# A change to a kernel

A Trainium2 kernel in raw Bass. Each change is traced through the code before it is run; then its result is given, and at the end why.

## The inputs

From the reference program:

~~~python
D_MODEL = 1024
BATCH = 1
SEQ = 1024
DEPTH = 1
PLE_DIM = 256
D_MIX = D_MODEL
GLA_WIDTH = D_MIX // 2
GDN_WIDTH = D_MIX - GLA_WIDTH
GLA_HEADS = 4
GLA_DV = GLA_WIDTH // GLA_HEADS
GLA_DK = GLA_DV // 2
GLA_GATE_RANK = 16
GLA_GATE_NORM = 16.0
GDN_HEADS = 4
GDN_DK = GDN_WIDTH // GDN_HEADS
GDN_DV = GDN_WIDTH // GDN_HEADS
GDN_QKV = 2 * GDN_HEADS * GDN_DK + GDN_HEADS * GDN_DV
CONV_WIDTH = 4
CHUNK = 64
N_EXPERTS = 32
TOP_K = 4
D_FF = D_MODEL
SWIGLU_LIMIT = 7.0
SWIGLU_ALPHA = 1.702
MOE_BLOCK = 128
EPS = 1e-6
IN_SPLITS = (GLA_HEADS * GLA_DK, GLA_HEADS * GLA_DK, GLA_WIDTH, GLA_WIDTH, GLA_GATE_RANK,
             GDN_QKV, GDN_WIDTH, GDN_HEADS, GDN_HEADS)
D_IN = 2 * GLA_HEADS * GLA_DK + 2 * GLA_WIDTH + GLA_GATE_RANK + GDN_QKV + GDN_WIDTH + 2 * GDN_HEADS
kernel_name = 'hybrid_gla_gdn_moe_ple_block'
_drawn_inputs = setup_inputs
def setup_inputs(seed: int = 0) -> dict:
    key = jax.random.key(seed)
    ks = jax.random.split(key, 24)
    f32 = jnp.float32
    def nrm(k, shape, scale):
        return jax.random.normal(k, shape, f32) * scale
    def gain(k, shape):
        return 1.0 + 0.02 * jax.random.normal(k, shape, f32)
    dt = jnp.exp(jax.random.uniform(ks[9], (DEPTH, GDN_HEADS), f32, math.log(1e-3), math.log(1e-1)))
    return {
        'x': nrm(ks[0], (BATCH, SEQ, D_MODEL), 1.0),
        'p': nrm(ks[1], (DEPTH, BATCH, SEQ, PLE_DIM), 1.0),
        'g_mix': gain(ks[2], (DEPTH, D_MODEL)),
        'w_in': nrm(ks[3], (DEPTH, D_MODEL, D_IN), D_MODEL ** -0.5),
        'w_gla_gate': nrm(ks[4], (DEPTH, GLA_GATE_RANK, GLA_HEADS * GLA_DK), GLA_GATE_RANK ** -0.5),
        'b_gla_gate': nrm(ks[5], (DEPTH, GLA_HEADS * GLA_DK), 0.1),
        'g_gla_out': gain(ks[6], (DEPTH, GLA_DV)),
        'w_conv': nrm(ks[7], (DEPTH, CONV_WIDTH, GDN_QKV), CONV_WIDTH ** -0.5),
        'gdn_a_log': jnp.log(jax.random.uniform(ks[8], (DEPTH, GDN_HEADS), f32, 1.0, 16.0)),
        'gdn_dt_bias': dt + jnp.log(-jnp.expm1(-dt)),
        'g_gdn_out': gain(ks[10], (DEPTH, GDN_DV)),
        'w_out': nrm(ks[11], (DEPTH, D_MIX, D_MODEL), D_MIX ** -0.5),
        'g_moe': gain(ks[12], (DEPTH, D_MODEL)),
        'w_router': nrm(ks[13], (DEPTH, D_MODEL, N_EXPERTS), D_MODEL ** -0.5),
        'b_router': nrm(ks[14], (DEPTH, N_EXPERTS), 0.01),
        'w_gate_up': nrm(ks[15], (DEPTH, N_EXPERTS, D_MODEL, 2 * D_FF), D_MODEL ** -0.5),
        'b_gate_up': nrm(ks[16], (DEPTH, N_EXPERTS, 2 * D_FF), 0.01),
        'w_down': nrm(ks[17], (DEPTH, N_EXPERTS, D_FF, D_MODEL), D_FF ** -0.5),
        'b_down': nrm(ks[18], (DEPTH, N_EXPERTS, D_MODEL), 0.01),
        'g_ple_in': gain(ks[19], (DEPTH, D_MODEL)),
        'w_ple_gate': nrm(ks[20], (DEPTH, D_MODEL, D_MODEL), D_MODEL ** -0.5),
        'w_ple_proj': nrm(ks[21], (DEPTH, PLE_DIM, D_MODEL), PLE_DIM ** -0.5),
        'g_ple_post': gain(ks[22], (DEPTH, D_MODEL)),
        'g_final': gain(ks[23], (D_MODEL,)),
    }
def setup_inputs(seed=0):
    import zlib
    import numpy as np
    out = dict(_drawn_inputs(seed))
    spreads = {}
    factors = {'b_gate_up': 8.0,
     'b_down': 8.0,
     'g_ple_in': 21.683,
     'g_ple_post': 21.101,
     'g_final': 8.476}
    for name, (base, spread) in spreads.items():
        noise = np.random.default_rng([zlib.crc32(name.encode()), seed]).standard_normal(out[name].shape)
        drawn = base * np.exp(spread * noise) if base else spread * noise
        out[name] = jnp.asarray(drawn.astype(out[name].dtype))
    for name, factor in factors.items():
        out[name] = (out[name] * factor).astype(out[name].dtype)
    return out
~~~

## The kernel

This version passes the check below. Parts that the changes do not touch are left out, as marked.

~~~python
from contextlib import ExitStack, contextmanager
import numpy as np
import concourse.bass as bass
from concourse import mybir
F32 = mybir.dt.float32
F32R = mybir.dt.float32r
BF16 = mybir.dt.bfloat16
I32 = mybir.dt.int32
U32 = mybir.dt.uint32
ALU = mybir.AluOpType
ACT = mybir.ActivationFunctionType
AX = mybir.AxisListType
P = 128
T, D = 1024, 1024
NT, KT = T // P, D // P
# ... lines 16 to 18 left out
GK = 64
PLE = 256
E, TOPK, FF = 32, 4, 1024
EPS = 1e-6
HALF = 512
C_GQK, C_GV, C_GR, C_GLR, C_QKV, C_DZ, C_DAB = 0, 512, 1024, 1536, 1552, 3088, 3600
NQKV = 12
TAPS = 4
CAP = 192
ROUNDS = -(-T // CAP)
Y_FIRST, Y_ROUND = (E + 1) * CAP, E * CAP
PASSES = ((192, 2), (182, 1), (174, 1), (168, 1), (158, 1), (152, 2), (146, 3), (142, 2), (134, 6), (128, 3), (124, 2),
          (120, 2), (116, 2), (112, 2), (108, 2))
NARROW = sum(ranks for columns, ranks in PASSES if columns > P)
SQ = 32
QUARTERS = P // SQ
PIECE = D // QUARTERS
BLOCKS, BLOCKS_NARROW = CAP // SQ, P // SQ
LEVELS = 6
K_ID, K_TRI, K_CHUNK, K_HALF, K_STRICT, K_ONES, K_LEVEL = 0, 128, 256, 384, 640, 768, 896
K_IOTA = K_LEVEL + LEVELS * P
K_TOK = K_IOTA + CAP
K_E = K_TOK + 2 * NT
K_SPARE = K_E + E
K_BLOCK = K_SPARE + E
K_QUARTER = K_BLOCK + P // 32
K_FOLD = K_QUARTER + 1
K_END = K_FOLD + P
R_MIX, R_PLE, R_BG, R_GLA, R_GDN, R_CONV = 0, 8, 16, 18, 19, 20
R_END = R_CONV + TAPS * NQKV
def constants():
# ... lines 50 to 59 left out
    for l in range(LEVELS):
        m = 1 << l
        block = (i[:, None] // (2 * m)) == (i[None, :] // (2 * m))
# ... lines 63 to 76 left out
    def sem(name):
        sems.append(nc.alloc_semaphore(name=f"{stage}_{name}"))
        return sems[-1]
# ... lines 80 to 84 left out
Y, GN, BETA, BN, EBN, KDS, BKE, SP, AB = range(9)
def keep_running(pe, bank, source, times):
    for _ in range(times):
        pe.matmul(bank, source[:, 0:P], source[:, P:P + HALF], start=True, stop=True)
def project(nc, g, sem):
# ... lines 90 to 96 left out
    with ExitStack() as ph:
        def sb(name, shape, dt=F32):
            return ph.enter_context(nc.sbuf_tensor(name, shape, dt))
# ... lines 100 to 103 left out
        across = sb("project_across", [P, 2, HALF])
# ... lines 105 to 107 left out
        ps = ph.enter_context(nc.psum_tensor("project_psum", [P, 8, HALF], F32))
# ... lines 109 to 112 left out
        turned, n_hi_done, norm_ready, par_turned, par_ready = (sem(n) for n in ("x_turned", "norm_hi", "norm_ready", "par_turned", "par_ready"))
# ... lines 114 to 124 left out
        ident = g.k[:, K_ID:K_ID + P]
# ... lines 126 to 135 left out
        rows = [work[:, i, 0:HALF] for i in range(2)]
# ... lines 137 to 140 left out
        block = ph.enter_context(nc.Block())
        @block.sync
        def _(sp):
# ... lines 144 to 175 left out
        def _(pool):
            pool.memset(g.gqkT[:, 0, 0:P + HALF], 0.0).then_inc(blank, 1)
            for n, u in enumerate(BACK):
                i, h = UNITS[u]
                kind, j = KINDS[i]
                if kind == "gv":
                    pool.wait_ge(gv_kept, n + 1)
                    dst = g.gv_dram
                else:
                    pool.wait_ge(gate_kept, n - 2 * NH + 1)
                    dst = g.gates_dram[0 if kind == "gr" else 1]
                with nc.allow_non_contiguous_dma(reason="the 128 columns of one head"):
                    pool.dma_start(dst.rearrange("(t p) d -> p t d", p=P)[:, 4 * h:4 * h + 4, j * P:(j + 1) * P],
                                   rows[n % 2].rearrange("p (t c) -> p t c", t=4)).then_inc(rows_out[n % 2], 16)
            for s in rows_out:
                pool.wait_ge(s, 16 * len(BACK) // 2)
        @block.tensor
        def _(pe):
# ... lines 194 to 280 left out
        def _(act):
# ... lines 282 to 366 left out
            for u, (i, h) in enumerate(UNITS):
# ... lines 368 to 371 left out
                if kind == "gqk":
                    act.activation(g.gqkT[:, j, cols], src, ACT.Copy,
                                   scale=GK ** -0.5 if j < 2 else 1.0).then_inc(emptied, 1)
# ... lines 375 to 417 left out
        def _(dve):
# ... lines 419 to 428 left out
            def scale(t):
# ... lines 430 to 530 left out
def w_in_pieces(w_in):
    first = {"gqk": C_GQK, "qkv": C_QKV, "gv": C_GV, "gr": C_GR, "dz": C_DZ}
# ... lines 533 to 535 left out
    return np.ascontiguousarray(np.concatenate(cols, axis=1).reshape(KT, P, -1, P).transpose(2, 1, 0, 3).reshape(-1, P, D))
def gla(nc, g, sem):
    STEPS = [("diag", p) for p in range(2)] + [(l, p) for l in range(LEVELS) for p in range(2)]
    with ExitStack() as ph:
        def sb(name, shape, dt=F32):
            return ph.enter_context(nc.sbuf_tensor(name, shape, dt))
# ... lines 542 to 549 left out
        S = sb("gla_states", [P, 2, NC, P])
# ... lines 551 to 554 left out
        ps = ph.enter_context(nc.psum_tensor("gla_psum", [P, 8, HALF], F32))
# ... lines 556 to 563 left out
        ident = g.k[:, K_ID:K_ID + P]
        block = ph.enter_context(nc.Block())
# ... lines 566 to 575 left out
        def _(sp):
            sp.dma_start(g.gv[:], g.gv_dram.rearrange("(t p) d -> p t d", p=P)).then_inc(gv_in, 16)
            for t in range(NT):
                if t >= 2:
                    sp.wait_ge(normed, NH * (t - 1))
                sp.dma_start(gate[:, t % 2, :], g.gates_dram[0].rearrange("(t p) d -> t p d", p=P)[t]).then_inc(gate_in[t % 2], 16)
        @block.gpsimd
        def _(pool):
            def k_distance(n):
                level, p = STEPS[n]
                if n >= 4:
                    pool.wait_ge(q_done, n - 3)
                    pool.wait_ge(k_done, n - 3)
                pool.tensor_tensor(halves(dist[:, n % 2, :], level)[0], middle(level, p), halves(b[:, p, :], level)[0], ALU.subtract).then_inc(k_dist, 1)
            k_distance(2)
            pool.memset(A[:], 0.0).then_inc(zeroed, 1)
            k_distance(3)
            for n in range(2, len(STEPS)):
                level, p = STEPS[n]
                pool.wait_ge(decay_done, n - 1)
                if n >= 4:
                    pool.wait_ge(score_done, 2 * (n - 1))
                else:
                    pool.wait_ge(blanked, 2 * (n - 1))
                pool.tensor_tensor(halves(K[:, n % 2, :], level)[0], halves(g.gqkT[:, 2 + p, :], level)[0], halves(dist[:, n % 2, :], level)[0],
                                   ALU.mult).then_inc(k_done, 1)
                if n + 2 < len(STEPS):
                    k_distance(n + 2)
            pool.memset(qe[:], 0.0).then_inc(rest_zeroed, 1)
            pool.memset(S[:, :, 0, :], 0.0).then_inc(rest_zeroed, 1)
        @block.tensor
        def _(pe):
# ... lines 608 to 683 left out
        def _(act):
# ... lines 685 to 722 left out
        def _(dve):
# ... lines 724 to 796 left out
def delta(nc, g, sem):
    with ExitStack() as ph:
        def sb(name, shape, dt=F32):
            return ph.enter_context(nc.sbuf_tensor("dn_" + name, shape, dt))
# ... lines 801 to 811 left out
        S = sb("state", [P, 2, G])
        stat = sb("stat", [P, 2, NT, NH])
        first_root = sb("first_root", [P, 1])
        ps = ph.enter_context(nc.psum_tensor("dn_psum", [P, 8, HALF], F32))
        wT = E_
        half_rows = [slice(C * r, C * (r + 1)) for r in range(2)]
        ident, tri = g.k[:, K_ID:K_ID + P], g.k[:, K_TRI:K_TRI + P]
        def heads(ap):
            return ap.rearrange("p (h c) -> p h c", h=NH)
        def narrow(ap):
# ... lines 822 to 848 left out
        block = ph.enter_context(nc.Block())
        @block.sync
        def _(sp):
            sp.wait_ge(w_kept, 2 * NT)
            for t in range(NT):
                if t >= 2:
                    sp.wait_ge(normed, NH * (t - 1))
                for rows, other in (half_rows, half_rows[::-1]):
                    sp.dma_start(tmp[rows, NORM_GATE[t % 2], :], g.gates_dram[1].rearrange("(t p) d -> t p d", p=P)[t][other]).then_inc(gate_in[t % 2], 16)
        @block.gpsimd
        def _(pool):
# ... lines 860 to 892 left out
        def _(pe):
# ... lines 894 to 1033 left out
        def _(act):
# ... lines 1035 to 1040 left out
            for t in range(NT):
# ... lines 1042 to 1044 left out
                for h in range(NH):
                    act.activation(bk[:, t, h * P:(h + 1) * P], ps[:, KN, h * P:(h + 1) * P], ACT.Copy,
                                   scale=small[:, BKE, t, h:h + 1]).then_inc(nat_done, 1)
                    act.activation(g.qkvT[:, NH + h, t * P:(t + 1) * P], ps[:, KN, h * P:(h + 1) * P], ACT.Copy,
                                   scale=small[:, KDS, t, h:h + 1]).then_inc(nat_done, 1)
# ... lines 1050 to 1052 left out
                for h in range(NH):
                    act.activation(g.qkvT[:, 2 * NH + h, t * P:(t + 1) * P], ps[:, VN, h * P:(h + 1) * P], ACT.Copy,
                                   scale=small[:, BETA, t, h:h + 1]).then_inc(v_done, 1)
# ... lines 1056 to 1069 left out
            for t in range(NT):
                act.wait_ge(sol_done, 2 * t + 1)
                for r in range(2):
                    act.copy(wT[:, t, :].rearrange("p (h r c) -> p h r c", h=NH, r=2)[:, :, r, :], narrow(ps[:, w_bank(t) + r, 0:H])).then_inc(w_kept, 1)
            act.activation(first_root[:], g.eps[:, 0:1], ACT.Sqrt)
            def keep_out(t):
                act.wait_ge(o_turned, t + 1)
                for r, other in enumerate(half_rows[::-1]):
                    act.activation(g.mixB[:, :, t * P + other.start:t * P + other.stop], narrow(ps[:, 6 + r, 0:H]), ACT.Copy,
                                   scale=g.par[:, R_GDN:R_GDN + 1]).then_inc(o_kept, 1)
            for t in range(NT):
# ... lines 1081 to 1085 left out
                act.activation(stat[:, 1, t, :], stat[:, 0, t, :], ACT.Sqrt, scale=1.0 / P, bias=g.eps[:, 0:1]).then_inc(roots, 1)
# ... lines 1087 to 1090 left out
        def _(dve):
            def scale(t):
# ... lines 1093 to 1097 left out
            for t in range(NT):
# ... lines 1099 to 1115 left out
                for rows in half_rows:
                    dve.tensor_tensor(narrow(LT[rows, t, :]), heads(ps[rows, KK[t % 2], :])[:, :, rows], heads(tmp[rows, 4, :])[:, :, rows], ALU.mult).then_inc(prod, 1)
# ... lines 1118 to 1160 left out
def route(nc, g, sem):
    with ExitStack() as ph:
        def sb(name, shape, dt=F32):
            return ph.enter_context(nc.sbuf_tensor("rt_" + name, shape, dt))
# ... lines 1165 to 1171 left out
        rows = xnT[:, 0:4]
# ... lines 1173 to 1185 left out
        ps = ph.enter_context(nc.psum_tensor("rt_psum", [P, 8, HALF], F32))
        ident = g.k[:, K_ID:K_ID + P]
        w_out_in = [sem(f"w_out_in{i}") for i in range(KT // 2)]
        w_in_s, bc_in, rows_in = sem("router_in"), sem("broadcasts_in"), sem("bias_rows_in")
# ... lines 1190 to 1192 left out
        proj, summed, squared, rooted, inv_done, normed = (sem(n) for n in ("projected", "summed", "squared", "rooted", "inverse", "normed"))
        turned, kept, logits, logit_sb, top_done, index_done, index_f, hot_done, chosen_done = (sem(n) for n in (
            "turned", "kept", "logits", "logit_kept", "top", "top_index", "top_index_f", "hot", "chosen"))
# ... lines 1196 to 1201 stand in the diff
        def _(sp):
            for i, s in enumerate(w_out_in):
                sp.dma_start(w_out[:, 2 * i:2 * i + 2, :], g.w_out.rearrange("a (k p) n -> p (a k) n", p=P)[:, 2 * i:2 * i + 2, :]).then_inc(s, 16)
            for t in range(2):
                sp.dma_start(xt[:, t], g.x.rearrange("(t p) d -> t p d", p=P)[t]).then_inc(x_in[t], 16)
            sp.dma_start(w_router[:], g.w_router.rearrange("a (k p) n -> p (a k) n", p=P)).then_inc(w_in_s, 16)
            sp.dma_start(gain[:], g.g_moe.rearrange("a d -> (a d)").partition_broadcast(P)).then_inc(bc_in, 16)
            sp.dma_start(b_router[:], g.b_router.rearrange("a d -> (a d)").partition_broadcast(P)).then_inc(bc_in, 16)
            sp.dma_start(rows[:, 0:4], g.b_gate_up.rearrange("a e (j c) -> (a e j) c", c=P).rearrange("(q r) c -> r q c", r=P)).then_inc(rows_in, 16)
            sp.dma_start(down_rows, g.b_down.rearrange("a e n -> (a e) n")).then_inc(rows_in, 16)
            for i in range(7):
                sp.dma_start(ring_slot(g, i).rearrange("p (k n) -> p k n", k=KT), weight_source(g, 0, i)).then_inc(g.w_in_ring[i], 16)
            for t in range(NT):
                if t >= 2:
                    sp.wait_ge(summed, t - 1)
                    sp.dma_start(xt[:, t % 2], g.x.rearrange("(t p) d -> t p d", p=P)[t]).then_inc(x_in[t % 2], 16)
                if t >= 1:
                    sp.wait_ge(normed, t)
                    sp.dma_start(g.xn_dram.rearrange("(t p) d -> t p d", p=P)[t - 1], xn[:, (t - 1) % 2]).then_inc(xn_out[(t - 1) % 2], 16)
            sp.wait_ge(squared, NT)
            sp.wait_ge(b_turned, 1)
            sp.dma_start(ring_slot(g, 7).rearrange("p (k n) -> p k n", k=KT), weight_source(g, 0, 7)).then_inc(g.w_in_ring[7], 16)
            sp.wait_ge(normed, NT)
# ... lines 1225 to 1230 stand in the diff
                pe.wait_ge(rows_in, 32)
                for q in range(4):
                    pe.transpose(ps[:, 6, q * P:(q + 1) * P], rows[:, q], ident)
                for j in range(KT):
                    mm = pe.transpose(ps[:, 7, j * E:(j + 1) * E], down_rows.rearrange("e (c j) -> e j c", j=KT)[:, j], ident[0:E, 0:E])
                mm.then_inc(b_turned, 1)
            def project_tile(t):
                if t >= 2:
                    pe.wait_ge(summed, t - 1)
                for k in range(KT):
# ... lines 1241 to 1243 left out
                    for half in range(2):
                        mm = pe.matmul(ps[:, 2 * (t % 2) + half, :], mix, w_out[:, k, half * HALF:(half + 1) * HALF],
# ... lines 1246 to 1296 left out
        def _(act):
            def keep_turned(t):
                for q in range(2):
                    act.wait_ge(turned, 2 * t + q + 1)
                    if t >= 1:
                        act.wait_ge(parts, t)
                    act.copy(xnT[:, 4 * q:4 * q + 4, :], ps[:, 4 + q, :].rearrange("p (k c) -> p k c", k=4)).then_inc(kept, 1)
            def root(t):
                act.wait_ge(summed, t + 1)
                if t >= 1:
                    act.wait_ge(squared, t)
                act.activation(scratch, g.h[:, t, :], ACT.Square, accum_out=stat[:, 0, t:t + 1]).then_inc(squared, 1)
                act.wait_ge(squared, t + 1)
                act.activation(stat[:, 1, t:t + 1], stat[:, 0, t:t + 1], ACT.Sqrt, scale=1.0 / D, bias=g.eps[:, 0:1]).then_inc(rooted, 1)
            root(0)
            root(1)
            for t in range(NT):
                keep_turned(t)
                act.wait_ge(parts, t + 1)
                if t >= 1:
                    act.wait_ge(logits, t)
                act.copy(parts_T[:], ps[:, 4, 0:P]).then_inc(parts_kept, 1)
                if t + 2 < NT:
                    root(t + 2)
            for t in range(NT):
                act.wait_ge(neg_done, t + 1)
                act.activation(top[:, t, 0:TOPK], top[:, t, 0:TOPK], ACT.Exp, bias=neg[:, t, 0:1], accum_out=neg[:, t, 1:2]).then_inc(exp_done, 1)
        @block.vector
        def _(dve):
            for n, col in enumerate((K_STRICT, K_ONES)):
                dve.tensor_copy(sums_by[:, n, :], g.k[:, col:col + P]).then_inc(sums_ready, 1)
            for rows_of in groups:
                dve.tensor_copy(stack[rows_of, :], ident[rows_of, rows_of]).then_inc(stacked, 1)
            dve.wait_ge(bc_in, 32)
            iota_e = g.k[:, K_E:K_E + E]
            def norm(t):
                dve.wait_ge(proj, t + 1)
                dve.wait_ge(x_in[t % 2], 16 * (t // 2 + 1))
                dve.tensor_tensor(g.h[:, t, :], ps[:, 2 * (t % 2):2 * (t % 2) + 2, :].rearrange("p a c -> p (a c)"), xt[:, t % 2],
                                  ALU.add).then_inc(summed, 1)
# ... lines 1337 to 1392 left out
def weight_pieces(w_gate_up, w_down):
    gu = w_gate_up[0].reshape(E, P, KT, 2, 4, 256).transpose(0, 4, 3, 1, 2, 5).reshape(E, 8, P, KT * 256)
    down = w_down[0].reshape(E, 4, 2, P, P, KT).transpose(0, 1, 3, 2, 5, 4).reshape(E, 4, P, 2 * D)
    return np.ascontiguousarray(gu), np.ascontiguousarray(down)
class Experts:
    GATE_UP = [(0, 1), (2, 3)]
    DOWN = [(4, 0), (4, CAP), (5, 0), (5, CAP), (6, 0), (6, CAP), (7, P), (7, P + CAP)]
    SPARE, LIST = 6, 7
    def __init__(self, nc, g, sem, ph):
        self.nc, self.g = nc, g
        def sb(name, shape, dt=F32):
            return ph.enter_context(nc.sbuf_tensor("ex_" + name, shape, dt))
        self.xT = sb("xT", [P, KT, CAP])
        self.hT = sb("hT", [P, FF // P, CAP])
        self.yT = sb("yT", [P, KT, CAP])
        self.step = sb("step", [P, 2, NT, E])
        self.weigh = sb("weigh", [P, NT, TOPK, E])
        self.rows = sb("rows", [P, BLOCKS, PIECE])
        self.y = sb("y", [P, BLOCKS, PIECE])
# ... lines 1412 to 1415 left out
        self.spare = sb("spare", [P, E])
        self.late = sb("late", [P, E])
        self.base = sb("base", [P, E])
# ... lines 1419 to 1427 stand in the diff
        self.up = sb("up", [P, 2, 2, CAP])
        self.sig = sb("sig", [P, 2, 2, CAP])
        self.ps = ph.enter_context(nc.psum_tensor("ex_psum", [P, 8, HALF], F32))
        self.marked = sem("marked")
        self.list_summed = sem("list_summed")
        self.listed = sem("listed")
        self.spread, self.folded = sem("list_spread"), sem("list_folded")
        self.rows_in = sem("rows_in")
        self.x_turned, self.y_turned = sem("x_turned"), sem("y_turned")
        self.gu_done = sem("gate_up_done")
        self.gu_kept = sem("gate_up_kept")
        self.sig_done = sem("sigmoid")
        self.act_step = sem("activation_steps")
        self.h_done = sem("hT")
# ... lines 1442 to 1448 stand in the diff
        self.order_step, self.order_ready = sem("order_steps"), sem("order_ready")
        self.slot_step, self.slot_prod, self.slot_done = sem("slot_steps"), sem("slot_products"), sem("slots")
        self.share_inv, self.share_done = sem("share_inverse"), sem("shares")
        self.filled = sem("round_rows_filled")
        self.ident = g.k[:, K_ID:K_ID + P]
    def dve_find(self, dve, x, e):
        dve.wait_ge(self.list_summed, x)
        dve.tensor_tensor(self.mark[:], self.g.k[:, K_IOTA:K_IOTA + CAP].unsqueeze(1).to_broadcast([P, NT, CAP]),
# ... lines 1457 to 1464 stand in the diff
        pool.wait_ge(self.listed, x + 1)
        pool.wait_ge(self.x_turned, x).then_inc(self.rows_free, 1)
# ... lines 1467 to 1472 stand in the diff
        pe.wait_ge(self.yT_kept, kept)
# ... lines 1474 to 1480 stand in the diff
        dve.wait_ge(self.folded, x)
        block = self.g.k[:, K_BLOCK:K_BLOCK + BLOCKS_NARROW]
        dve.tensor_tensor(self.spread_a[:], block.unsqueeze(1).to_broadcast([P, 2, BLOCKS_NARROW]),
                          self.ps[:, self.LIST, 0:2].unsqueeze(2).to_broadcast([P, 2, BLOCKS_NARROW]), ALU.mult).then_inc(self.spread, 2 if narrow else 1)
        if not narrow:
            n, more = CAP - P, BLOCKS - BLOCKS_NARROW
            dve.tensor_tensor(self.spread_b[:], block[0:n, 0:more].unsqueeze(1).to_broadcast([n, 2, more]),
                              self.ps[0:n, self.LIST, 2:4].unsqueeze(2).to_broadcast([n, 2, more]), ALU.mult).then_inc(self.spread, 1)
    def pe_fold(self, pe, x, narrow=False):
# ... lines 1490 to 1498 stand in the diff
        if landed is not None:
            dve.wait_ge(self.rows_in, landed)
        quarter = self.g.k[:, K_QUARTER:K_QUARTER + 1]
        with self.nc.allow_low_precision(reason="token numbers, summed in float32"):
            n = BLOCKS_NARROW if narrow else BLOCKS
# ... lines 1504 to 1513 stand in the diff
        dve.scalar_tensor_tensor(out=self.key[:, 1:E], in0=self.tally[:, 1:E], scalar=float(E), in1=numbers[:, 1:E],
                                 op0=ALU.mult, op1=ALU.add).then_inc(step, 1)
        dve.memset(self.key[:, 0:1], float(2 * T * E)).then_inc(step, 1)
        dve.wait_ge(step, 3)
        dve.tensor_tensor(self.pairs[:], down(self.key[:]), across(self.key[:]), ALU.is_gt).then_inc(step, 1)
# ... lines 1519 to 1521 left out
        dve.tensor_scalar(self.base[:], self.rank[:], 1.0, float(CAP), ALU.add, ALU.mult).then_inc(step, 1)
        dve.tensor_tensor(self.pairs[:], down(self.rank[:]), across(numbers), ALU.is_equal).then_inc(step, 1)
        dve.wait_ge(step, 7)
        dve.memset(self.order[:, E:E + 1], E).then_inc(step, 1)
        with self.nc.allow_low_precision(reason="whole numbers below 2**24, summed in float32"):
# ... lines 1527 to 1533 stand in the diff
            dve.wait_ge(step, 12)
            dve.tensor_scalar(self.key[:], self.spare[:], -1.0, float(CAP), ALU.mult, ALU.add).then_inc(step, 1)
            dve.wait_ge(step, 13)
            dve.tensor_tensor(self.step[:, 0], g.place[:, :, 0:E], every(self.key[:]), ALU.is_ge).then_inc(step, 1)
            dve.tensor_tensor(self.late[:], self.tally[:], self.key[:], ALU.is_gt).then_inc(step, 1)
            dve.wait_ge(step, 15)
            dve.tensor_tensor(self.step[:, 0], self.step[:, 0], every(self.spare[:]), ALU.mult).then_inc(step, 1)
# ... lines 1541 to 1546 left out
            dve.tensor_tensor(self.pairs[:], self.pairs[:], down(self.tally[:]), ALU.mult).then_inc(step, 1)
# ... lines 1548 to 1552 left out
    def dve_slots(self, dve):
# ... lines 1554 to 1556 left out
        for r in range(1, ROUNDS):
            dve.tensor_scalar(self.step[:, 1], place_of, float(r * CAP), float(Y_ROUND - CAP), ALU.is_ge, ALU.mult).then_inc(self.slot_step, 1)
# ... lines 1559 to 1561 left out
        for k in range(TOPK):
            dve.tensor_tensor(self.weigh[:, :, k, :], g.hot[:, :, k, :], self.step[:, 0], ALU.mult).then_inc(self.slot_prod, 1)
        dve.wait_ge(self.slot_prod, TOPK)
        with self.nc.allow_low_precision(reason="whole numbers below 2**24, summed in float32"):
# ... lines 1566 to 1569 left out
        dve.tensor_tensor(g.share[:], g.top[:, :, 0:TOPK], g.neg[:, :, 1:2].to_broadcast([P, NT, TOPK]), ALU.mult).then_inc(self.share_done, 1)
    def dve_turn_x(self, dve, x, landed, after, narrow=False):
        n = BLOCKS_NARROW if narrow else BLOCKS
        dve.wait_ge(self.rows_in, landed)
        dve.wait_ge(self.gu_done, after)
        dve.transpose(self.xT[:, :, 0:n * SQ].rearrange("p j (b s) -> p j b s", s=SQ),
                      self.rows[:, 0:n, :].rearrange("p b (r j) -> p j b r", r=SQ)).then_inc(self.x_turned, 1)
    def pe_gate_up(self, pe, m, turned, c, width):
        gate_bank, up_bank = self.GATE_UP[c % 2]
        if c == 0:
            pe.wait_ge(self.x_turned, turned)
        pe.wait_ge(self.gu_kept, 16 * m + 4 * c + 4)
        for half, bank in ((0, gate_bank), (1, up_bank)):
# ... lines 1583 to 1590 left out
    def dve_gate_up(self, dve, m, e, c):
# ... lines 1592 to 1594 left out
        for i in range(2):
            bias = self.g.b_gu[:, bass.ds(e, 1), 2 * c + i:2 * c + i + 1].rearrange("p a b -> p (a b)")
            dve.tensor_scalar(gate[:, i], self.ps[:, gate_bank, i * CAP:(i + 1) * CAP], bias, 7.0, ALU.add, ALU.min).then_inc(self.gu_kept, 1)
        dve.wait_ge(self.gu_done, 8 * m + 2 * c + 2)
        for i in range(2):
            bias = self.g.b_gu[:, bass.ds(e, 1), 8 + 2 * c + i:8 + 2 * c + i + 1].rearrange("p a b -> p (a b)")
            dve.tensor_scalar(up[:, i], self.ps[:, up_bank, i * CAP:(i + 1) * CAP], bias, -7.0, ALU.add, ALU.max).then_inc(self.gu_kept, 1)
        dve.wait_ge(self.gu_kept, 16 * m + 4 * c + 4 + 8)
# ... lines 1603 to 1609 left out
    def act_sigmoid(self, act, m, c):
        act.wait_ge(self.gu_kept, 16 * m + 4 * c + 2 + 8)
        act.wait_ge(self.act_step, 8 * m + 2 * c + 2)
        act.activation(self.sig[:, c % 2], self.gate[:, c % 2], ACT.Sigmoid, scale=1.702).then_inc(self.sig_done, 1)
    def pe_down(self, pe, m, c, width):
        w = ring_slot(self.g, 8 + c).rearrange("p (k j q) -> p k j q", k=2, j=KT)
        pe.wait_ge(self.g.w_in_ring[8 + c], 16 * m + 16)
        if c == 0:
            pe.wait_ge(self.yT_kept, 8 * m + 4)
            pe.wait_ge(self.listed, m + 2)
# ... lines 1620 to 1626 left out
    def act_down(self, act, m, e):
        act.wait_ge(self.dn_done, 4 * m + 4)
        act.wait_ge(self.y_turned, m + 1)
        for j in (6, 7, 0, 1, 2, 3, 4, 5):
            bank, first = self.DOWN[j]
            bias = self.g.b_dn[:, bass.ds(e, 1), j:j + 1].rearrange("p a b -> p (a b)")
            act.activation(self.yT[:, j, :], self.ps[:, bank, first:first + CAP], ACT.Identity, bias=bias).then_inc(self.yT_kept, 1)
    def dve_turn_y(self, dve, y, narrow=False):
        n = BLOCKS_NARROW if narrow else BLOCKS
        dve.wait_ge(self.yT_kept, 8 * y + 4)
        dve.wait_ge(self.y_out, 16 * QUARTERS * y + 16)
        dve.transpose(self.y[:, 0:n, :].rearrange("p b (r j) -> p b j r", r=SQ),
                      self.yT[:, :, 0:n * SQ].rearrange("p j (b s) -> p b j s", s=SQ)).then_inc(self.y_turned, 1)
    def store(self, sp, y, region, narrow=False):
        n = BLOCKS_NARROW if narrow else BLOCKS
        sp.wait_ge(self.y_turned, y + 1)
        for a in range(QUARTERS):
            sp.dma_start(region[0:n * SQ, a * PIECE:(a + 1) * PIECE].rearrange("(b s) r -> s b r", s=SQ),
                         self.y[a * SQ:(a + 1) * SQ, 0:n, :]).then_inc(self.y_out, 16)
def experts(nc, g, sem):
    with ExitStack() as ph:
        x = Experts(nc, g, sem, ph)
        block = ph.enter_context(nc.Block())
        def rows(region):
            return g.y_dram.rearrange("(r n) d -> r n d", n=CAP)[bass.ds(region, 1)].rearrange("a n d -> (a n) d")
        def load(sp, e, i):
            pieces, at = (g.w_gate_up, i) if i < 8 else (g.w_down, i - 8)
            src = pieces[bass.ds(e, 1), at].rearrange("a p n -> (a p) n").rearrange("p (k n) -> p k n", k=slot_tiles(i))
            sp.dma_start(ring_slot(g, i).rearrange("p (k n) -> p k n", k=slot_tiles(i)), src).then_inc(g.w_in_ring[i], 16)
        def overflow(eng, body, start=None, end=None):
            most = eng.value_load(g.count[0:1, E:E + 1], min_val=0, max_val=T)
            with eng.If(most > CAP):
                n_reg = eng.alloc_register("n_" + str(eng.engine).split(".")[-1])
                eng.reg_mov(n_reg, 0)
                with eng.Fori(1, ROUNDS) as r:
                    if start is not None:
                        start(r)
                    with eng.Fori(0, E) as e:
                        count = eng.value_load(x.sorted_count[0:1, bass.ds(e, 1)], min_val=0, max_val=T)
                        with eng.If(count > r * CAP):
                            n = eng.snap(n_reg, min_val=0, max_val=E * ROUNDS)
                            body(n, r, e)
                            eng.reg_add(n_reg, n_reg, 1)
                if end is not None:
# ... lines 1671 to 1677 stand in the diff
            unused = g.y_dram[(NARROW + 1) * CAP:Y_FIRST, :].rearrange("(r n) d -> n r d", n=CAP)[P:CAP]
            blank = x.y[0:CAP - P, 0:QUARTERS, :].rearrange("p b r -> p (b r)")
            sp.dma_start(unused, blank.unsqueeze(1).to_broadcast([CAP - P, E - NARROW, D])).then_inc(x.y_out, 16)
            sp.wait_ge(x.order_ready, 1)
            for first, end in ((0, NARROW + 1), (NARROW + 1, E - 1)):
                with sp.Fori(first, end) as e:
                    following = x.expert_at(sp, e + 1)
                    for i in range(12):
# ... lines 1686 to 1690 left out
                        if i == 7:
                            x.store(sp, e, rows(e), narrow=first > NARROW)
# ... lines 1693 to 1705 left out
            for y in range(E - 1, E + 1):
                x.store(sp, y, rows(y), narrow=True)
            def body(n, r, e):
# ... lines 1709 to 1713 left out
                sp.wait_ge(x.y_out, 16 * QUARTERS * n + 16 * QUARTERS * (E + 2) + 16).then_inc(x.pass_stored, 1)
            def fill(r):
                into = g.y_dram[Y_FIRST:, :].rearrange("(r n p) d -> r p n d", r=ROUNDS - 1, p=P)[bass.ds(r - 1, 1)]
                sp.dma_start(into.rearrange("a p n d -> (a p) n d"),
                             x.y[:, 0:QUARTERS, :].rearrange("p b r -> p (b r)").unsqueeze(1).to_broadcast([P, Y_ROUND // P, D])).then_inc(x.filled, 16)
                sp.wait_ge(x.filled, 16 * r).then_inc(x.fill_seen, 1)
            overflow(sp, body, fill, load_embedding)
            sp.wait_ge(x.y_out, 16 * QUARTERS * (E + 1) + 16)
        @block.gpsimd
# ... lines 1723 to 1729 stand in the diff
                x.gather(pool, e + 1, narrow=True)
            def body(n, r, e):
                x.gather(pool, n + E + 1)
                pool.wait_ge(x.rows_in, x.rows_total_late(n))
            overflow(pool, body)
            pool.wait_ge(x.rows_in, x.rows_total(E, True))
# ... lines 1736 to 1745 stand in the diff
                    if c == 0:
                        x.pe_list(pe, e + 1, 8 * e + 4, narrow_x)
                    if c == 1:
# ... lines 1749 to 1751 left out
            def passes(first, end, columns):
                cuts = sorted({first, end} | {c for c in (NARROW - 1,) if first < c < end})
                for lo, hi in zip(cuts, cuts[1:]):
                    if hi == lo + 1:
                        one_pass(lo, columns, lo + 1 >= NARROW)
                    else:
                        with pe.Fori(lo, hi) as e:
                            one_pass(e, columns, lo + 1 >= NARROW)
            first = 0
            for columns, ranks in PASSES:
                passes(first, first + ranks, columns)
                first += ranks
            def body(n, r, e):
# ... lines 1765 to 1767 left out
                for c in range(4):
                    x.pe_gate_up(pe, m, n + E + 2, c, CAP)
                for c in range(4):
                    x.pe_down(pe, m, c, CAP)
# ... lines 1772 to 1777 stand in the diff
                for c in range(4):
                    x.act_sigmoid(act, e, c)
                x.act_down(act, e, expert)
            def body(n, r, e):
                m = n + E
                for c in range(4):
                    x.act_sigmoid(act, m, c)
                expert = x.expert_at(act, e)
                x.act_down(act, m, expert)
            overflow(act, body)
# ... lines 1788 to 1802 stand in the diff
                    x.dve_slots(dve)
                with dve.Fori(first, end) as e:
                    x.dve_find(dve, e + 1, x.expert_at(dve, e + 1, E))
                    expert = x.expert_at(dve, e)
                    for c in range(4):
                        x.dve_gate_up(dve, e, expert, c)
# ... lines 1809 to 1815 stand in the diff
            x.dve_turn_y(dve, E, narrow=True)
            def body(n, r, e):
                m = n + E
# ... lines 1819 to 1821 left out
                x.dve_list(dve, n + E + 1, x.rows_total_late(n) - 16 * BLOCKS)
                x.dve_turn_x(dve, n + E + 1, x.rows_total_late(n), 8 * m)
# ... lines 1824 to 1826 left out
            def shift(r):
                dve.wait_ge(x.filled, 16 * r)
                dve.tensor_scalar(g.place[:], g.place[:], -float(CAP), None, ALU.add).then_inc(x.shifted, 1)
                dve.wait_ge(x.shifted, r).then_inc(x.shift_seen, 1)
            overflow(dve, body, shift)
def split_product(pe, out, left_hi, left_lo, right_hi, right_lo, tiles, before=None):
# ... lines 1833 to 1839 left out
def finish(nc, g, sem):
    with ExitStack() as ph:
        def sb(name, shape, dt=F32):
            return ph.enter_context(nc.sbuf_tensor("fi_" + name, shape, dt))
        w_gate, w_proj, post, final = g.ple_weights
        w_hi, w_lo = sb("w_gate_hi", [P, KT, D], F32R), sb("w_gate_lo", [P, KT, D], F32R)
        y = [sb("rows", [P, TOPK, D]), g.ring_a[:, 0:2].rearrange("p s (k n) -> p (s k) n", n=D)]
# ... lines 1847 to 1855 left out
        ps = ph.enter_context(nc.psum_tensor("fi_psum", [P, 8, HALF], F32))
        ident = g.k[:, K_ID:K_ID + P]
        out_dram = g.out.rearrange("a (t p) d -> (a t) p d", p=P)
        y_in, out_s = [sem(f"rows_in{i}") for i in range(2)], [sem(f"out{i}") for i in range(2)]
        first_in = [sem(f"first_rows_in{k}") for k in range(TOPK)]
# ... lines 1861 to 1867 left out
        block = ph.enter_context(nc.Block())
# ... lines 1869 to 1871 left out
        def _(sp):
            for t in range(NT - 1):
                sp.wait_ge(o_done, t + 1)
                sp.dma_start(out_dram[t], normed[:, t % 2]).then_inc(out_s[t % 2], 16)
            for half in range(2):
                cols = slice(half * HALF, (half + 1) * HALF)
                sp.wait_ge(o_done, NT + half)
                sp.dma_start(out_dram[NT - 1][:, cols], normed[:, (NT - 1) % 2, cols]).then_inc(out_s[(NT - 1) % 2], 16)
            sp.wait_ge(out_s[0], 16 * NT // 2)
            sp.wait_ge(out_s[1], 16 * NT // 2 + 16)
        @block.gpsimd
        def _(pool):
            def gather_rows(source):
                for t in range(NT):
                    if t >= 2:
                        pool.wait_ge(mixed, TOPK * (t - 1))
                    if t == 1:
                        pool.wait_ge(w_lo_done, 4)
                    for k in range(TOPK):
                        pool.indirect_dma_start(out=y[t % 2][:, k, :], out_offset=None, in_=source,
                                                in_offset=bass.IndirectOffsetOnAxis(ap=g.slot[:, t, k:k + 1], axis=0)).then_inc(first_in[k] if t == 0 else y_in[t % 2], 16)
            most = pool.value_load(g.count[0:1, E:E + 1], min_val=0, max_val=T)
            with pool.If(most <= CAP):
                gather_rows(g.y_dram[0:Y_FIRST, :])
            with pool.Else():
                gather_rows(g.y_dram)
            for k in range(TOPK):
                pool.wait_ge(first_in[k], 16)
            pool.wait_ge(y_in[0], 16 * TOPK * (NT // 2 - 1))
            pool.wait_ge(y_in[1], 16 * TOPK * NT // 2)
        @block.tensor
        def _(pe):
# ... lines 1904 to 1910 left out
            def turn(t):
# ... lines 1912 to 1953 left out
        def _(act):
# ... lines 1955 to 1970 left out
            def sigmoid(t):
                act.wait_ge(gated, t + 1)
                act.wait_ge(inv, t + 1)
                products = ps[:, 2 * (t % 2):2 * (t % 2) + 2, :].rearrange("p a c -> p (a c)")
# ... lines 1975 to 2008 left out
            for half in range(2):
# ... lines 2010 to 2013 left out
                products = ps[:, 2 * (last % 2) + half, :]
# ... lines 2015 to 2024 left out
        def _(dve):
# ... lines 2026 to 2121 left out
def program(nc, arrays, out):
# ... lines 2123 to 2135 left out
    g.xn_dram = nc.dram_tensor("xn_dram", (T, D), F32).ap()
    g.y_dram = nc.dram_tensor("y_dram", (Y_FIRST + (ROUNDS - 1) * Y_ROUND, D), F32).ap()
    with ExitStack() as ctx:
        def sb(name, shape, dt=F32):
            return ctx.enter_context(nc.sbuf_tensor(name, shape, dt))
# ... lines 2141 to 2146 left out
        with ExitStack() as mixed:
            with ExitStack() as mixers:
                g.dab = mixers.enter_context(nc.sbuf_tensor("dab", [P, NT, 8], F32))
                g.small = mixers.enter_context(nc.sbuf_tensor("head_small", [P, 9, NT, NH], F32))
# ... lines 2151 to 2153 left out
                with ExitStack() as gl:
# ... lines 2155 to 2158 left out
                    g.gv = gl.enter_context(nc.sbuf_tensor("gv", [P, NT, HALF], F32))
# ... lines 2160 to 2170 left out
            g.place = sb("place", [P, NT, E + 1])
            g.top = sb("top", [P, NT, 8])
            g.neg = sb("neg", [P, NT, 2])
# ... lines 2174 to 2179 stand in the diff
            g.hot = routed.enter_context(nc.sbuf_tensor("hot", [P, NT, TOPK, E], F32))
            g.ring_b = routed.enter_context(nc.sbuf_tensor("weight_ring_b", [P, 12 - RING_A, 2 * D], F32))
            with stage_signals(nc, "route") as sem:
# ... lines 2183 to 2206 left out
~~~

## The check

Each version is built for the chip and then run in the instruction-level simulator with its race detector on. The run must end, and the outputs must be finite and agree with the reference within bounds. A version can fail by a data race, a semaphore race, a deadlock, NaN or inf, wrong values, a read of memory that it has not written, or a refusal by the build. The simulator fills memory that was never written with NaN and refuses most reads of bytes that still belong to an earlier tile.

## Change 1, to the kernel above

~~~diff
--- before.py
+++ after.py
@@ -1196,6 +1196,7 @@
         places, spot_done, place_done, neg_done, exp_done, list_done = (sem(n) for n in (
             "places", "spot", "place_kept", "neg_top", "exp_top", "dummy_place"))
         totals, total_done = sem("totals"), sem("counts")
+        list_constants = sem("list_constants_ready")
         parts, parts_kept, stacked = sem("logit_parts"), sem("logit_parts_kept"), sem("identity_stack_ready")
         block = ph.enter_context(nc.Block())
         @block.sync
@@ -1225,6 +1226,11 @@
             sp.dma_start(g.xn_dram.rearrange("(t p) d -> t p d", p=P)[NT - 1], xn[:, (NT - 1) % 2]).then_inc(xn_out[(NT - 1) % 2], 16)
             for s in xn_out:
                 sp.wait_ge(s, 16 * NT // 2)
+        @block.gpsimd
+        def _(pool):
+            pool.tensor_copy(g.fold[:], g.k[:, K_FOLD:K_FOLD + P]).then_inc(list_constants, 1)
+            pool.tensor_copy(g.token[:], g.k[:, K_TOK:K_TOK + 2 * NT]).then_inc(list_constants, 1)
+            pool.wait_ge(list_constants, 2)
         @block.tensor
         def _(pe):
             def turn_biases():
@@ -1419,9 +1425,7 @@
         self.order = sb("order", [P, E + 1], I32)
         self.sorted_count = sb("sorted_count", [P, E], I32)
         self.mark = sb("mark", [P, NT, CAP], BF16)
-        self.token = sb("token", [P, 2 * NT], BF16)
         self.list = sb("list", [P, BLOCKS], U32)
-        self.fold = sb("fold", [P, P], BF16)
         self.spread_a = sb("spread_a", [P, 2, BLOCKS_NARROW], BF16)
         self.spread_b = sb("spread_b", [CAP - P, 2, BLOCKS - BLOCKS_NARROW], BF16)
         self.gate = sb("gate", [P, 2, 2, CAP])
@@ -1442,7 +1446,8 @@
         self.dn_done = sem("down_done")
         self.yT_kept = sem("yT_kept")
         self.y_out = sem("y_out")
-        self.ready, self.y_zero = sem("ready"), sem("y_zero")
+        self.y_zero, self.banks_zero = sem("y_zero"), sem("banks_zero")
+        self.first_rows = [sem(f"first_rows_in{b}") for b in range(BLOCKS)]
         self.rows_free, self.pass_stored, self.fill_seen, self.shift_seen = (
             sem(n) for n in ("gather_rows_free", "pass_stored", "fill_seen", "shift_seen"))
         self.shifted = sem("places_shifted")
@@ -1457,8 +1462,8 @@
                           self.g.place[:, :, bass.ds(e, 1)].to_broadcast([P, NT, CAP]), ALU.is_equal).then_inc(self.marked, 1)
     def rows_total(self, x, narrow):
         if narrow:
-            return 16 * BLOCKS_NARROW * x + 16 * (BLOCKS_NARROW + NARROW * (BLOCKS - BLOCKS_NARROW))
-        return 16 * BLOCKS * x + 16 * BLOCKS
+            return 16 * BLOCKS_NARROW * x + 16 * (BLOCKS_NARROW + NARROW * (BLOCKS - BLOCKS_NARROW)) - 16 * BLOCKS
+        return 16 * BLOCKS * x
     def rows_total_late(self, n):
         return 16 * BLOCKS * n + self.rows_total(E, True) + 16 * BLOCKS
     def gather(self, pool, x, narrow=False):
@@ -1467,6 +1472,16 @@
         for b in range(BLOCKS_NARROW if narrow else BLOCKS):
             pool.indirect_dma_start(out=self.rows[:, b, :], out_offset=None, in_=self.g.xn_dram.rearrange("t (a n) -> (t a) n", a=QUARTERS),
                                     in_offset=bass.IndirectOffsetOnAxis(ap=self.list[:, b:b + 1], axis=0)).then_inc(self.rows_in, 16)
+    def first_gather(self, pool):
+        pool.wait_ge(self.listed, 1).then_inc(self.rows_free, 1)
+        for b in range(BLOCKS):
+            pool.indirect_dma_start(out=self.rows[:, b, :], out_offset=None, in_=self.g.xn_dram.rearrange("t (a n) -> (t a) n", a=QUARTERS),
+                                    in_offset=bass.IndirectOffsetOnAxis(ap=self.list[:, b:b + 1], axis=0)).then_inc(self.first_rows[b], 16)
+    def dve_first_turns(self, dve):
+        for b in range(BLOCKS):
+            dve.wait_ge(self.first_rows[b], 16)
+            turn = dve.transpose(self.xT[:, :, b * SQ:(b + 1) * SQ], self.rows[:, b, :].rearrange("p (r j) -> p j r", r=SQ))
+        turn.then_inc(self.x_turned, 1)
     def pe_list(self, pe, x, kept, narrow=False):
         pe.wait_ge(self.marked, x + 1)
         pe.wait_ge(self.spread, 2 * x)
@@ -1474,7 +1489,7 @@
         for width, lo, at in ((P, 0, 0),) if narrow else ((P, 0, 0), (CAP - P, P, 2)):
             for t in range(NT):
                 mm = pe.matmul(self.ps[0:width, self.LIST, at:at + 2], self.mark[:, t, lo:lo + width],
-                               self.token[:, 2 * t:2 * t + 2], start=(t == 0), stop=(t == NT - 1))
+                               self.g.token[:, 2 * t:2 * t + 2], start=(t == 0), stop=(t == NT - 1))
         mm.then_inc(self.list_summed, 1)
     def dve_spread(self, dve, x, narrow=False):
         dve.wait_ge(self.list_summed, x + 1)
@@ -1490,9 +1505,9 @@
         pe.wait_ge(self.spread, 2 * x + 2)
         pe.wait_ge(self.listed, x)
         for v in range(2):
-            mm = pe.matmul(self.ps[:, self.LIST, 8:8 + BLOCKS_NARROW], self.fold[:], self.spread_a[:, v], start=(v == 0), stop=(v == 1))
+            mm = pe.matmul(self.ps[:, self.LIST, 8:8 + BLOCKS_NARROW], self.g.fold[:], self.spread_a[:, v], start=(v == 0), stop=(v == 1))
         for v in range(0 if narrow else 2):
-            mm = pe.matmul(self.ps[:, self.LIST, 8 + BLOCKS_NARROW:8 + BLOCKS], self.fold[0:CAP - P, :], self.spread_b[:, v], start=(v == 0), stop=(v == 1))
+            mm = pe.matmul(self.ps[:, self.LIST, 8 + BLOCKS_NARROW:8 + BLOCKS], self.g.fold[0:CAP - P, :], self.spread_b[:, v], start=(v == 0), stop=(v == 1))
         mm.then_inc(self.folded, 1)
     def dve_list(self, dve, x, landed, narrow=False):
         dve.wait_ge(self.folded, x + 1)
@@ -1504,10 +1519,9 @@
             dve.tensor_scalar(self.list[:, 0:n], self.ps[:, self.LIST, 8:8 + n], quarter, None, ALU.add).then_inc(self.listed, 1)
     def dve_order(self, dve):
         g, step = self.g, self.order_step
-        numbers, spare_at = g.k[:, K_E:K_E + E], g.k[:, K_SPARE:K_SPARE + E]
+        numbers = g.k[:, K_E:K_E + E]
         down = lambda a: a.unsqueeze(1).to_broadcast([P, E, E])
         across = lambda a: a.unsqueeze(2).to_broadcast([P, E, E])
-        every = lambda a: a.unsqueeze(1).to_broadcast([P, NT, E])
         products = self.weigh[:].rearrange("p t k e -> p (t k) e")
         dve.tensor_copy(self.tally[:], g.count[:, 0:E]).then_inc(step, 1)
         dve.wait_ge(step, 1)
@@ -1527,7 +1541,15 @@
             dve.tensor_tensor(products, self.pairs[:], down(numbers), ALU.mult).then_inc(step, 1)
             dve.wait_ge(step, 9)
             dve.tensor_reduce(self.order[:, 0:E], products, AX.X, ALU.add).then_inc(step, 1)
-            dve.wait_ge(step, 10)
+        dve.wait_ge(step, 10)
+    def dve_fit(self, dve):
+        g, step = self.g, self.order_step
+        spare_at = g.k[:, K_SPARE:K_SPARE + E]
+        down = lambda a: a.unsqueeze(1).to_broadcast([P, E, E])
+        across = lambda a: a.unsqueeze(2).to_broadcast([P, E, E])
+        every = lambda a: a.unsqueeze(1).to_broadcast([P, NT, E])
+        products = self.weigh[:].rearrange("p t k e -> p (t k) e")
+        with self.nc.allow_low_precision(reason="whole numbers below 2**24, summed in float32"):
             dve.tensor_tensor(products, self.pairs[:], across(spare_at), ALU.mult).then_inc(step, 1)
             dve.wait_ge(step, 11)
             dve.tensor_reduce(self.spare[:], products.rearrange("p r e -> p e r"), AX.X, ALU.add).then_inc(step, 1)
@@ -1671,7 +1693,8 @@
                     end()
         @block.sync
         def _(sp):
-            sp.wait_ge(x.rows_in, x.rows_total(0, False))
+            for landed in x.first_rows:
+                sp.wait_ge(landed, 16)
             for i in range(8, 12):
                 load(sp, 0, i)
             sp.wait_ge(x.y_zero, 1)
@@ -1723,7 +1746,7 @@
         def _(pool):
             pool.memset(x.y[:], 0.0).then_inc(x.y_zero, 1)
             pool.memset(x.yT[:], 0.0).then_inc(x.yT_kept, 4)
-            x.gather(pool, 0)
+            x.first_gather(pool)
             with pool.Fori(0, NARROW - 1) as e:
                 x.gather(pool, e + 1)
             with pool.Fori(NARROW - 1, E) as e:
@@ -1736,10 +1759,10 @@
         @block.tensor
         def _(pe):
             keep_running(pe, x.ps[:, x.SPARE, :], g.k, 1)
-            pe.wait_ge(x.ready, 2)
             x.pe_list(pe, 0, 4)
             x.pe_fold(pe, 0)
             keep_running(pe, x.ps[:, x.SPARE, :], g.k, 8)
+            pe.wait_ge(x.banks_zero, 1)
             def one_pass(e, width, narrow_x):
                 for c in range(4):
                     x.pe_gate_up(pe, e, e + 1, c, width)
@@ -1772,6 +1795,8 @@
             overflow(pe, body)
         @block.scalar
         def _(act):
+            act.activation(x.ps[:, 0:6, :].rearrange("p b (a c) -> p (b a) c", c=P), x.ident.unsqueeze(1).to_broadcast([P, 6 * HALF // P, P]),
+                           ACT.Copy, scale=0.0).then_inc(x.banks_zero, 1)
             act.wait_ge(x.order_ready, 1)
             with act.Fori(0, E) as e:
                 expert = x.expert_at(act, e)
@@ -1788,15 +1813,13 @@
         @block.vector
         def _(dve):
             dve.memset(x.list[:], 0).then_inc(x.act_step, 2)
-            dve.tensor_copy(x.fold[:], g.k[:, K_FOLD:K_FOLD + P]).then_inc(x.ready, 1)
-            dve.tensor_copy(x.token[:], g.k[:, K_TOK:K_TOK + 2 * NT]).then_inc(x.ready, 1)
             x.dve_find(dve, 0, 0)
             x.dve_spread(dve, 0)
             x.dve_list(dve, 0, None)
-            dve.memset(x.ps[:, x.LIST, P:P + 2 * CAP], 0.0).then_inc(x.gu_kept, 4)
-            dve.memset(x.ps[:, 0:6, :], 0.0).then_inc(x.gu_kept, 4)
-            x.dve_turn_x(dve, 0, x.rows_total(0, False), 0)
+            dve.memset(x.ps[:, x.LIST, P:P + 2 * CAP], 0.0).then_inc(x.gu_kept, 8)
             x.dve_order(dve)
+            x.dve_first_turns(dve)
+            x.dve_fit(dve)
             for first, end in ((0, NARROW - 1), (NARROW - 1, NARROW), (NARROW, NARROW + 1), (NARROW + 1, E)):
                 narrow = first + 1 >= NARROW
                 if first == NARROW - 1:
@@ -1809,7 +1832,7 @@
                         if c == 0:
                             x.dve_spread(dve, e + 1, narrow)
                         if c == 1:
-                            x.dve_list(dve, e + 1, x.rows_total(e, first >= NARROW), narrow)
+                            x.dve_list(dve, e + 1, None, narrow)
                         if c == 2:
                             x.dve_turn_y(dve, e, first - 1 >= NARROW)
                     x.dve_turn_x(dve, e + 1, x.rows_total(e + 1, narrow), 8 * e + 8, narrow)
@@ -2174,6 +2197,8 @@
             g.slot = sb("slot", [P, NT, TOPK], U32)
             g.share = sb("share", [P, NT, TOPK])
             g.count = sb("count", [P, E + 1], I32)
+            g.token = sb("token_numbers", [P, 2 * NT], BF16)
+            g.fold = sb("fold_blocks", [P, P], BF16)
             g.b_gu = sb("bias_gate_up", [P, E, 2 * FF // P])
             g.b_dn = sb("bias_down", [P, E, D // P])
             routed = ctx.enter_context(ExitStack())
~~~

### Trace

1. The hunks in order.
 - route: new semaphore `list_constants`; a new gpsimd program with two `tensor_copy` calls into `g.fold`, `g.token`.
 - Experts: `self.token`, `self.fold` dropped; `ready` dropped; `banks_zero` and six `first_rows` semaphores added.
 - `rows_total` falls by 96; `first_gather` and `dve_first_turns` added.
 - `pe_list`, `pe_fold` read `g.token`, `g.fold`.
 - `dve_order` split into `dve_order` and `dve_fit`.
 - SP waits on `first_rows`; Pool calls `first_gather`; PE loses the `ready` wait and gains `banks_zero`.
 - ACT zeroes PSUM banks 0 to 5; DVE loses that memset, gives `gu_kept` 8 at once, and is reordered.
 - `dve_list` in the loop gets `None`; two tensors are added in `program`.

2. The constants. `pool.tensor_copy(g.fold[:], g.k[:, K_FOLD:K_FOLD + P])` is SBUF to SBUF, which GpSimd may do; a cast from float32 to bf16 is the same conversion the removed DVE copies made. `g.k` is constant and only read. Does PE in experts read before it lands? Pool ends with `pool.wait_ge(list_constants, 2)` inside the route block, and experts opens another block after it. The writes are complete when Pool leaves route. The tensors are allocated with `sb` of `ctx`, before `routed` is opened, so they live through both stages. Growth while route runs is 32 + 256 bytes a partition; in experts the same bytes leave `ex_`. Closed.

3. Does removal of `pe.wait_ge(x.ready, 2)` take another ordering away? The first `pe_list` waits `marked` 1, which DVE posts after `dve_find`; the two operands were produced a stage earlier. `pe_fold` waits `spread` 2. Nothing else hung on `ready`.

4. Counts of `rows_in`. BLOCKS is 6, BLOCKS_NARROW 4, and NARROW is 2+1+1+1+1+2+3+2+6 = 19. Gather 0 no longer counts. Wide gathers are 1 to 18 (Fori 0 to 17, index e + 1), narrow ones 19 to 32.
 - x = 1: `rows_total(1, False)` = 96, one wide gather.
 - x = 18: 1728, eighteen wide gathers.
 - x = 19, narrow: 64·19 + 16·(4 + 38) − 96 = 1216 + 672 − 96 = 1792 = 1728 + 64.
 - x = 32: 2048 + 576 = 2624 = 1728 + 14·64.
 - Overflow n = 0: 2624 + 96, one more wide gather; the list wait is 2624.
 All agree with the posts.

5. Does `dve_list(dve, e + 1, None, narrow)` overwrite `self.list` while gather e still reads it? For e = 0 DVE has run `dve_first_turns`, which waits all six `first_rows` at 16. For e = 1 the previous trip ended in `dve_turn_x(dve, 1, 96, 8, ...)`, which waits `rows_in` 96. For e = 19 the trip at 18 ended waiting 1792. Each wait is earlier in the same DVE queue, so the removed wait repeated one already met.
 Could increments of gather e + 2 satisfy the wait for gather e + 1? That gather waits `x_turned` e + 2, which DVE posts only after the wait. No.

6. The first turn. `first_gather` waits `listed` 1 and posts `first_rows[b]` to 16 each, one DMA per semaphore, so the warning on two DMAs sharing a semaphore does not bite. Each `dve.transpose` takes `rows[:, b, :]` as [128, 8, 32] (256 = 32·8) into `xT[:, :, 32b:32b+32]`, also [128, 8, 32]. The old call was the same 32 by 32 blocks in j, b order. Blocks 0 to 5 fill 192 columns.
 Only the last transpose posts `x_turned`. Could PE read xT columns 0 to 159, or gather 1 overwrite rows 0 to 4, before an earlier transpose ends? The Trainium skill page on TensorE states that VectorE's queue is strict FIFO, and its VectorE page says the next operation does not start until the pipe empties. The caution there is about data read by the next DVE instruction without a semaphore; these six touch disjoint blocks, and the semaphore rides on the last one's completion. That closes it, resting on in-order DVE completion.

7. The zeroing by ACT. The output rearranges banks 0 to 5 (3072 float32) to [128, 24, 128]; the source is ident broadcast to 6·512/128 = 24 repeats. The dtype is 4 bytes, so the PSUM write is legal; a finite identity times 0.0 is 0. Meanwhile PE writes bank 6 through `keep_running` and bank 7 in `pe_list`, `pe_fold`; DVE touches bank 7. Banks are disjoint from 0 to 5, so no collision.
 PE then waits `banks_zero` 1 before any pass. DVE reads of gate/up banks wait `gu_done`, and ACT reads of banks 4 and 5 wait `dn_done`; both follow PE's wait. Columns beyond a narrow width are therefore zero.

8. `gu_kept`. Initial total stays 8, now from the memset of `LIST` columns 128 to 511. PE m = 0: c = 0 waits 4, c = 1 waits 8, c = 2 waits 12, as before; c = 1 of m = 1 waits 24 (8 plus 16). Bank 7: DVE reads columns 8 to 13 in `dve_list`, then memsets; PE touches bank 7 next in `pe_list(1)`, after `pe_gate_up` has waited `gu_kept` and `x_turned` 1. No overlap.

9. The split. `dve_order` ends with `wait_ge(step, 10)`; `dve_fit` starts at post 11 and waits 11, so numbering is intact. `pairs`, `products`, `rank` are not written by the transposes between. `across`, `down`, `every`, `spare_at` are defined again in `dve_fit`; lines 1541 to 1546 and 1548 to 1552 are left out, so whether they use `numbers` is not visible. The printed lines of that half do not.
 g.place is adjusted after `dve_find(0)` as before. `order_ready` still has to be posted in this chain, with its waits unchanged.

10. Is there a cycle? DVE: find 0, spread 0, list 0, order, wait `first_rows`. Pool needs `listed` 1 only. PE list 0 needs `marked` and the `yT_kept` 4 that Pool posts before the gather; fold needs `spread`. ACT's zeroing needs nothing. SP waits the six gathers, then `y_zero`, then `order_ready` from DVE, which needs no SP work beyond the preloaded slots 0 to 7. Every chain ends.

11. Weighing. No printed line yields a fault. The riskiest new access is PE's read of xT after one increment for six transposes, closed by VectorE's strict FIFO order; next is the ACT write of banks 0 to 5, closed by `pe.wait_ge(x.banks_zero, 1)`. The remaining doubt is in the left-out half of `dve_fit` and the space total of route and finish. The forecast is that it passes.

Verdict before the run: it passes the check (chance of passing: 82 in 100).

### Result

The version passed the check. It also gave the right result on a Trainium2 chip.

## Why change 1 passed

A near version failed with a data race:

~~~text
PsumBankConflict: PSUM bank conflict (core 0): PE WRITE(ex_psum) and the earlier Activation WRITE(ex_psum) both use PSUM bank 0, partitions 0-31, and nothing orders them: the earlier instruction is Activation instruction #585 and engine PE is only synchronized with Activation instructions through #584.
Prior Instruction I-13510 : ACT Activation out=[dt.float32@ex_psum_set:[[4096, 128], [1, 3072]]] in=[dt.float32@constants_set:[[2069, 128], [0, 24], [1, 128]], 0, 0, 0] func=ActivationFunctionType.Copy  update:S[experts_gate_up_kept]+=4
[cut]
~~~

From that version to this one (the hunks that bear on the fault; 4 others are left out):

~~~diff
--- before.py
+++ after.py
@@ -1447,5 +1447,5 @@
         self.yT_kept = sem("yT_kept")
         self.y_out = sem("y_out")
-        self.y_zero = sem("y_zero")
+        self.y_zero, self.banks_zero = sem("y_zero"), sem("banks_zero")
         self.first_rows = [sem(f"first_rows_in{b}") for b in range(BLOCKS)]
         self.rows_free, self.pass_stored, self.fill_seen, self.shift_seen = (
@@ -1764,4 +1763,5 @@
             x.pe_fold(pe, 0)
             keep_running(pe, x.ps[:, x.SPARE, :], g.k, 8)
+            pe.wait_ge(x.banks_zero, 1)
             def one_pass(e, width, narrow_x):
                 for c in range(4):
@@ -1797,5 +1797,5 @@
         def _(act):
             act.activation(x.ps[:, 0:6, :].rearrange("p b (a c) -> p (b a) c", c=P), x.ident.unsqueeze(1).to_broadcast([P, 6 * HALF // P, P]),
-                           ACT.Copy, scale=0.0).then_inc(x.gu_kept, 4)
+                           ACT.Copy, scale=0.0).then_inc(x.banks_zero, 1)
             act.wait_ge(x.order_ready, 1)
             with act.Fori(0, E) as e:
@@ -1817,5 +1817,5 @@
             x.dve_spread(dve, 0)
             x.dve_list(dve, 0, None)
-            dve.memset(x.ps[:, x.LIST, P:P + 2 * CAP], 0.0).then_inc(x.gu_kept, 4)
+            dve.memset(x.ps[:, x.LIST, P:P + 2 * CAP], 0.0).then_inc(x.gu_kept, 8)
             x.dve_order(dve)
             x.dve_first_turns(dve)
~~~

The easiest place to break was the zeroing of PSUM banks 0 to 5, moved from DVE to ACT. The rule, in the code: a wait on a shared count proves a particular writer done only if the count cannot be reached without that writer.

In the near version ACT's zeroing ended in `.then_inc(x.gu_kept, 4)` and DVE's bank 7 memset in another `.then_inc(x.gu_kept, 4)`. PE's first trip waits `16 * m + 4 * c + 4`, which is 4, so DVE's increment alone meets it. Another first wait, `x_turned`, also comes from DVE. The message fits: PE's WRITE and ACT's WRITE, the `activation` that carries `experts_gate_up_kept` += 4, share bank 0 with nothing ordering them. The PE instruction is not printed; likely it is the first gate matmul, as `GATE_UP` begins with bank 0.

Here `pe.wait_ge(x.banks_zero, 1)` stands before any pass, and only ACT's zeroing posts that semaphore. DVE's memset posts 8, so the starting `gu_kept` of 8 is unchanged. The PSUM skill page states that two engines on one bank and quadrant collide, so the bank must be guarded by a semaphore.

The trace in hindsight. Step 7 decided it, with step 8 for the counts: it named the ACT write and closed it with `pe.wait_ge(x.banks_zero, 1)`.

Step 6 is false in "the next operation does not start until the pipe empties": the same VectorE page adds that a next operation that is not held starts earlier. Its in-order completion rests instead on the strict FIFO queue that the step also cites; the race-clean run and the chip's right result leave no visible harm.

Step 7's "Columns beyond a narrow width are therefore zero" rested on left-out matmul lines; `PASSES` starts at 192 columns, so later ones likely hold earlier finite results.

The sums of steps 4, 5 and 8 recount correctly: 19, 1728, 1792, 2624, 24. The pass settles step 9's left-out half of `dve_fit` and the space doubt.

To carry over. When initialising work moves to another engine, check whether the consumer's threshold on a shared semaphore can be met by the other poster alone; if so, look for a wait that only the moved write can satisfy.
